# A change to a kernel

A Trainium2 kernel in Tile. Each change is traced through the code before it is run; then its result is given, and at the end why.

## The inputs

From the reference program:

~~~python
D_MODEL = 1024
BATCH = 1
SEQ = 256
DEPTH = 1
DEC_BATCH = 1
DEC_SEQ = 2048
PAST_LEN = 128
GRID_W = 64
WIN_ROWS = 8
WIN_COLS = 16
NA_HEADS = 8
NA_HEAD_DIM = D_MODEL // 16
NA_WIDTH = NA_HEADS * NA_HEAD_DIM
F_GROUPS = 8
F_GROUP_DIM = D_MODEL // 16
F_WIDTH = F_GROUPS * F_GROUP_DIM
MIX_WIDTH = NA_WIDTH + F_WIDTH
IN_WIDTH = 4 * NA_WIDTH + 2 * F_WIDTH
Q_BLOCK_COLS = 16
N_COL_BLOCKS = GRID_W // Q_BLOCK_COLS
K_SLAB_COLS = 2 * Q_BLOCK_COLS
RMS_EPS = 1e-6
NEG_INF = -1e30
kernel_name = 'hybrid_na_fourier_encoder'
_drawn_inputs = setup_inputs
def setup_inputs(seed: int = 0) -> dict:
    key = jax.random.key(seed)
    ks = jax.random.split(key, 12)
    f32 = jnp.float32
    nrm = lambda k, shp: jax.random.normal(k, shp, f32)
    return {
        'x_prompt': nrm(ks[0], (BATCH, SEQ, D_MODEL)),
        'x_sample': nrm(ks[1], (DEC_BATCH, DEC_SEQ, D_MODEL)),
        'w_in': nrm(ks[2], (DEPTH, D_MODEL, IN_WIDTH)) * D_MODEL ** -0.5,
        'rpb': nrm(ks[3], (DEPTH, NA_HEADS, 2 * WIN_ROWS - 1, 2 * WIN_COLS - 1)) * 0.5,
        'w_fourier': nrm(ks[4], (DEPTH, F_WIDTH, F_WIDTH)) * F_WIDTH ** -0.5,
        'b_fourier': nrm(ks[5], (DEPTH, F_WIDTH)) * 0.01,
        'g_pre': 1.0 + 0.1 * nrm(ks[6], (DEPTH, D_MODEL)),
        'g_na': 1.0 + 0.1 * nrm(ks[7], (DEPTH, NA_WIDTH)),
        'g_f': 1.0 + 0.1 * nrm(ks[8], (DEPTH, F_WIDTH)),
        'w_out': nrm(ks[9], (DEPTH, MIX_WIDTH, D_MODEL)) * MIX_WIDTH ** -0.5,
        'g_post': 1.0 + 0.1 * nrm(ks[10], (DEPTH, D_MODEL)),
    }
def setup_inputs(seed=0):
    import zlib
    import numpy as np
    out = dict(_drawn_inputs(seed))
    spreads = {}
    factors = {'b_fourier': 7.811}
    for name, (base, spread) in spreads.items():
        noise = np.random.default_rng([zlib.crc32(name.encode()), seed]).standard_normal(out[name].shape)
        drawn = base * np.exp(spread * noise) if base else spread * noise
        out[name] = __import__('jax').numpy.asarray(drawn.astype(out[name].dtype))
    for name, factor in factors.items():
        out[name] = (out[name] * factor).astype(out[name].dtype)
    return out
~~~

## The kernel

This version passes the check below.

~~~python
from collections import deque
from contextlib import ExitStack
import numpy as np
import concourse.bacc as bacc
import concourse.bass as bass
import concourse.tile as tile
from concourse import mybir
from concourse.bass_utils import run_bass_kernel_spmd
F32 = mybir.dt.float32
F32R = mybir.dt.float32r
I32 = mybir.dt.int32
AF = mybir.ActivationFunctionType
ALU = mybir.AluOpType
PSUM = bass.MemoryType.PSUM
DRAM = bass.MemoryType.DRAM
TP, TS = 256, 2048
T = TP + TS
D = 1024
KC = 8
NA = 512
EPS = 1e-6
BIG = 1e30
NCOL = 1154
NG = 9
ORDER = [0, 1, 8, 2, 3, 4, 5, 6, 7]
LAG = 3
FS = 9
FN = 5
YB = 3
FR = 4
AS = 12
AR = 14
WS0 = 1
WB = 2
EB = 4
MEND = 108
MAN = {mybir.EngineType.Activation, mybir.EngineType.DVE, mybir.EngineType.Pool, mybir.EngineType.SP}
def constants():
    c = {}
    c["ident"] = np.eye(128, dtype=np.float32)
    n1 = np.arange(128)
    f1 = np.zeros((128, 128))
    for k1 in range(64):
        f1[:, 2 * k1] = np.cos(2 * np.pi * ((k1 * n1) % 128) / 128)
        f1[:, 2 * k1 + 1] = np.sin(2 * np.pi * ((k1 * n1) % 128) / 128) if k1 else (-1.0) ** n1
    c["f1"] = f1
    nrm = 1.0 / np.sqrt(2048 * 64)
    n2 = np.arange(16)
    d = np.zeros((128, 16, 128))
    for g in range(16):
        for kl in range(4):
            k1 = 4 * g + kl
            for k2 in range(16):
                if k1:
                    k = k1 + 128 * k2
                elif k2 < 8:
                    k = 128 * k2
                else:
                    k = 64 + 128 * (k2 - 8)
                co = np.cos(2 * np.pi * ((n2 * k) % 2048) / 2048) * nrm
                si = np.sin(2 * np.pi * ((n2 * k) % 2048) / 2048) * nrm
                ca = k2 * 4 + kl
                cb = 64 + ca
                r0 = (kl * 2) * 16 + n2
                r1 = (kl * 2 + 1) * 16 + n2
                if k1:
                    d[r0, g, ca] = co
                    d[r1, g, ca] = -si
                    d[r0, g, cb] = si
                    d[r1, g, cb] = co
                else:
                    r = r0 if k2 < 8 else r1
                    d[r, g, ca] = co
                    d[r, g, cb] = si
    c["d2"] = d
    dn = np.zeros((128, 2))
    dn[:16, 0] = ((-1.0) ** n2) * nrm
    c["dnyq"] = dn
    n = np.arange(256)[:, None]
    k = np.arange(129)[None, :]
    ang = 2 * np.pi * ((n * k) % 256) / 256
    f256 = np.concatenate([np.cos(ang), np.sin(ang)], axis=1) / np.sqrt(256 * 64)
    c["f256"] = f256.reshape(2, 128, 258).transpose(1, 0, 2)
    j = np.arange(64)
    a64 = 2 * np.pi * ((j[:, None] * j[None, :]) % 64) / 64
    cs = np.zeros((128, 2, 128))
    for b in range(2):
        s = slice(64 * b, 64 * b + 64)
        cs[s, 0, s] = np.cos(a64)
        cs[s, 1, s] = np.sin(a64)
    c["cs"] = cs
    cm = np.zeros((128, 2, 40))
    for p in range(128):
        cc = 31 - p % 32
        for b in range(2):
            qc = 32 * b + cc
            ws = min(max(qc - 8, 0), 48)
            kc = 24 * b + np.arange(40)
            cm[p, b] = np.where((kc >= ws) & (kc < ws + 16), 0.0, BIG)
    c["cmask"] = cm.reshape(128, 80)
    rm = np.zeros((128, 11))
    for p in range(128):
        rr = p // 32
        i = np.arange(11)
        rm[p] = np.where((i - rr >= 0) & (i - rr < 8), 0.0, BIG)
    c["rmask"] = rm
    return {k: np.ascontiguousarray(v.astype(np.float32)) for k, v in c.items()}
def layout(inp):
    a = {}
    x = np.concatenate([inp["x_prompt"].reshape(TP, D), inp["x_sample"].reshape(TS, D)], 0)
    a["xn"] = x
    a["xt"] = x.reshape(18, 128, KC, 128).transpose(0, 3, 2, 1)
    w = inp["w_in"][0].reshape(KC, 128, 6, 512)
    q, k, v, za, u, zf = [w[:, :, i] for i in range(6)]
    a["wvu"] = np.stack([m[:, :, h * 256:(h + 1) * 256].reshape(2, 4, 128, 256).transpose(0, 2, 1, 3)
                         for m in (v, u) for h in range(2)])
    a["wz"] = np.stack([m[:, :, h * 128:(h + 1) * 128].transpose(1, 0, 2) for m in (zf, za, k, q) for h in range(4)])
    rpb = inp["rpb"][0]
    rp = np.zeros((4, 8, 12, 79), rpb.dtype)
    for rr in range(4):
        rp[rr, :, :, 24:55] = rpb[:, 3 - rr:15 - rr, :]
    a["rp"] = rp.reshape(4, 96, 79)
    a["wf"] = inp["w_fourier"][0].reshape(4, 128, 512).transpose(1, 0, 2)
    a["bf"] = inp["b_fourier"][0].reshape(4, 128).T
    a["gpre"] = inp["g_pre"][0].reshape(KC, 128).T
    a["gmix"] = np.concatenate([inp["g_na"][0], inp["g_f"][0]]).reshape(8, 128).T
    a["wo"] = inp["w_out"][0].reshape(2, 4, 128, D)
    a["gpost"] = inp["g_post"][0].reshape(1, D)
    return {k: np.ascontiguousarray(v) for k, v in a.items()}
def pbc(ap, n=128):
    return bass.AP(tensor=ap.tensor, offset=ap.offset, ap=[[0, n]] + [list(d) for d in ap.ap[1:]])
def newton(nc, y, s, t):
    if y.shape[-1] == 1:
        nc.vector.scalar_tensor_tensor(out=t, in0=y, scalar=s, in1=y, op0=ALU.mult, op1=ALU.mult)
    else:
        nc.vector.tensor_tensor(out=t, in0=y, in1=y, op=ALU.mult)
        nc.vector.tensor_tensor(out=t, in0=t, in1=s, op=ALU.mult)
    nc.vector.tensor_scalar(t, t, -0.5, 1.5, ALU.mult, ALU.add)
def rsqrt_act(nc, pool, dst, ssum, n, scale):
    s = pool.tile([128, n], F32, tag="rs", name="rs")
    nc.vector.tensor_scalar(s, ssum, scale, EPS, ALU.mult, ALU.add)
    y = pool.tile([128, n], F32, tag="ry", name="ry")
    nc.scalar.activation(y, s, AF.Sqrt)
    nc.vector.reciprocal(y, y)
    t = pool.tile([128, n], F32, tag="rt", name="rt")
    newton(nc, y, s, t)
    nc.vector.tensor_tensor(out=dst, in0=y, in1=t, op=ALU.mult)
def rsqrt_dve(nc, pool, dst, ssum, n, scale):
    s = pool.tile([128, n], F32, tag="ds", name="ds")
    nc.vector.tensor_scalar(s, ssum, scale, EPS, ALU.mult, ALU.add)
    i = pool.tile([128, n], I32, tag="di", name="di")
    nc.vector.tensor_scalar(i, s.bitcast(I32), 1, None, ALU.logical_shift_right)
    nc.vector.tensor_scalar(i, i, -1, 0x5F3759DF, ALU.mult, ALU.add)
    y = i.bitcast(F32)
    t = pool.tile([128, n], F32, tag="dt", name="dt")
    for k in range(3):
        newton(nc, y, s, t)
        o = dst if k == 2 else pool.tile([128, n], F32, tag="dy%d" % k, name="dy")
        nc.vector.tensor_tensor(out=o, in0=y, in1=t, op=ALU.mult)
        y = o
def mm3(nc, out, lh, ll, rh, rl, first, last):
    nc.tensor.matmul(out, lh, rh, start=first, stop=False)
    nc.tensor.matmul(out, lh, rl, start=False, stop=False)
    nc.tensor.matmul(out, ll, rh, start=False, stop=last)
def build(tc, A, O):
    nc = tc.nc
    es = ExitStack()
    es.enter_context(tc.manual_schedule(engines={mybir.EngineType.PE}))
    cst = es.enter_context(tc.tile_pool(name="cst", bufs=1))
    dr = es.enter_context(tc.tile_pool(name="dr", bufs=1, space=DRAM))
    qD = dr.tile([4, 2, 64, 2, T], F32, name="qD")
    kD = dr.tile([4, 2, 64, 2, T], F32, name="kD")
    vD = dr.tile([2, 36, 32, 512], F32, name="vD")
    zD = dr.tile([2, 512, T], F32, name="zD")
    ZD = dr.tile([128, 16, 512], F32, name="ZD")
    uD = dr.tile([TP, 512], F32, name="uD")
    invD = dr.tile([1, T], F32, name="invD")
    sD = dr.tile([1, T], F32, name="sD")
    oD = dr.tile([T, D], F32, name="oD")
    yD = dr.tile([2, 4, 128, T], F32, name="yD")
    woD = dr.tile([2, 2, 4, 128, D], F32, name="woD")
    ident = cst.tile([128, 128], F32, name="ident")
    ones = cst.tile([128, 1], F32, name="ones")
    nc.vector.memset(ones, 1.0)
    gpre = cst.tile([128, KC], F32, name="gpre")
    gpq = cst.tile([128, KC], F32, name="gpq")
    gmix = cst.tile([128, KC], F32, name="gmix")
    bfs = cst.tile([128, 4], F32, name="bfs")
    invt = cst.tile([128, 18], F32, name="invt")
    invu = cst.tile([128, 16], F32, name="invu")
    invf = cst.tile([128, 18], F32, name="invf")
    inva = cst.tile([128, 18], F32, name="inva")
    dnyq = cst.tile([128, 2], F32, name="dnyq")
    cm = cst.tile([128, 2, 40], F32, name="cm")
    rmask = cst.tile([128, 11], F32, name="rmask")
    pf = ExitStack()
    gp = pf.enter_context(tc.tile_pool(name="gp", bufs=NG))
    ph = ExitStack()
    st = ph.enter_context(tc.tile_pool(name="st", bufs=2))
    hp = ph.enter_context(tc.tile_pool(name="hp", bufs=1))
    ps = ph.enter_context(tc.tile_pool(name="psA", bufs=5, space=PSUM))
    hH = hp.tile([128, KC, T], F32R, name="hH")
    hL = hp.tile([128, KC, T], F32R, name="hL")
    inv_bc = hp.tile([128, T], F32, name="inv_bc")
    def gt(shape, dtype, name):
        return gp.tile(shape, dtype, tag="g", name=name)
    def load(shape, src, name):
        t = gt(shape, F32, name)
        nc.sync.dma_start(t, src)
        return t
    def split(raw, shape, g, eng):
        eng.tensor_tensor(out=raw, in0=raw, in1=g.unsqueeze(2).to_broadcast(shape), op=ALU.mult)
        wh = gt(shape, F32R, "wh")
        nc.scalar.copy(wh, raw)
        wl = gt(shape, F32R, "wl")
        nc.vector.tensor_tensor(out=wl, in0=raw, in1=wh.bitcast(F32), op=ALU.subtract)
        return wh, wl
    WS = [128, 4, 256]
    def load_vu(i):
        return [load(WS, A["wvu"][i, j], "wr") for j in range(2)]
    def split_vu(raws, eng):
        return [split(raws[j], WS, gpre[:, 4 * j:4 * j + 4], eng) for j in range(2)]
    def xload(c):
        return load([128, KC, 128], A["xt"][c], "xr")
    raws = [load(WS, A["wvu"][0, 0], "wr")]
    nc.sync.dma_start(gpre, A["gpre"])
    xs = [xload(0)]
    raws.append(load(WS, A["wvu"][0, 1], "wr"))
    xs.append(xload(1))
    w = []
    for j in range(2):
        wh = gt(WS, F32R, "wh")
        wl = gt(WS, F32R, "wl")
        w.append((wh, wl))
    def split0(j):
        wh, wl = w[j]
        for k in range(4):
            g = gpre[:, 4 * j + k:4 * j + k + 1]
            nc.scalar.activation(wh[:, k], raws[j][:, k], AF.Copy, scale=g)
            nc.vector.scalar_tensor_tensor(out=wl[:, k], in0=raws[j][:, k], scalar=g, in1=wh[:, k].bitcast(F32),
                                           op0=ALU.mult, op1=ALU.subtract)
    split0(0)
    def proj_tok(out, cols, w):
        for k in range(KC):
            wh, wl = w[k // 4]
            mm3(nc, out, hH[:, k, cols], hL[:, k, cols], wh[:, k % 4, :], wl[:, k % 4, :], k == 0, k == KC - 1)
    def v_mm(t, w):
        p = ps.tile([128, 256], F32, tag="mm", name="pv")
        proj_tok(p, slice(t * 128, t * 128 + 128), w)
        return p
    def v_out(t, half, p):
        o = st.tile([128, 512], F32, tag="f", name="vo", bufs=3)
        nc.scalar.activation(o[:, :256], p, AF.Copy, scale=invt[:, t:t + 1])
        for r in range(2):
            nc.sync.dma_start(vD[:, 2 * t + r, :, half * 256:half * 256 + 256], o[64 * r:64 * r + 64, :256])
    f1 = st.tile([128, 128], F32, name="f1", bufs=1)
    f1h = st.tile([128, 128], F32R, name="f1h", bufs=1)
    f1l = st.tile([128, 128], F32R, name="f1l", bufs=1)
    for c in range(18):
        cs = slice(c * 128, c * 128 + 128)
        xr = xs[c]
        nc.scalar.copy(hH[:, :, cs], xr)
        (nc.gpsimd if c % 2 else nc.vector).tensor_tensor(out=hL[:, :, cs], in0=xr, in1=hH[:, :, cs].bitcast(F32),
                                                          op=ALU.subtract)
        if c == 0:
            split0(1)
        if True:
            nc.scalar.activation(xr, xr, AF.Square)
        else:
            nc.gpsimd.tensor_tensor(out=xr, in0=xr, in1=xr, op=ALU.mult)
        sq = st.tile([128, 128], F32, tag="sq", name="sq")
        nc.vector.tensor_reduce(out=sq, in_=xr.rearrange("p k t -> p t k"), axis=mybir.AxisListType.X, op=ALU.add)
        if c < 16:
            xs.append(xload(c + 2))
        if c == 16:
            raws = load_vu(1)
        vp = v_mm(c, w)
        if c % 2 == 0:
            psq, vp0 = sq, vp
        else:
            pst = ps.tile([128, 2], F32, tag="st", name="pst", bufs=1)
            nc.tensor.matmul(pst[:, 0:1], psq, ones, start=True, stop=True)
            nc.tensor.matmul(pst[:, 1:2], sq, ones, start=True, stop=True)
            rsqrt_act(nc, st, invt[:, c - 1:c + 1], pst, 2, 1.0 / D)
            v_out(c - 1, 0, vp0)
            v_out(c, 0, vp)
        if c == 7:
            for t, n in ((ident, "ident"), (gmix, "gmix"), (bfs, "bf"), (dnyq, "dnyq"), (rmask, "rmask"), (f1, "f1")):
                nc.sync.dma_start(t, A[n])
            nc.sync.dma_start(cm, A["cmask"].rearrange("p (b x) -> p b x", b=2))
            nc.vector.tensor_scalar(gpq, gpre, -0.125, None, ALU.mult)
            nc.scalar.copy(f1h, f1)
            nc.vector.tensor_tensor(out=f1l, in0=f1, in1=f1h.bitcast(F32), op=ALU.subtract)
    nc.sync.dma_start(invD.rearrange("o (t p) -> p (o t)", p=128), invt)
    nc.sync.dma_start(invu, invD[0:1, TP:].rearrange("o (p n) -> p (o n)", n=16))
    nc.sync.dma_start(inv_bc, pbc(invD[0:1, :]))
    w = split_vu(raws, nc.gpsimd)
    raws = load_vu(2)
    for t in range(18):
        v_out(t, 1, v_mm(t, w))
    pend = []
    def u_stage1(n2, half, uh, ul):
        pz = ps.tile([128, 256], F32, tag="pz", name="pz", bufs=2)
        mm3(nc, pz, f1h, f1l, uh[:, :256], ul[:, :256], True, True)
        z = st.tile([128, 512], F32, tag="f", name="z", bufs=3)
        nc.vector.tensor_copy(z[:, :256], pz)
        nc.sync.dma_start(ZD[:, n2, half * 256:half * 256 + 256], z[:, :256])
    BS = [128, KC, 128]
    for half in range(2):
        w = split_vu(raws, nc.gpsimd)
        if half == 0:
            raws = load_vu(3)
        hs = slice(half * 256, half * 256 + 256)
        for t in range(2):
            p = ps.tile([128, 256], F32, tag="mm", name="pu")
            proj_tok(p, slice(t * 128, t * 128 + 128), w)
            o = st.tile([128, 512], F32, tag="f", name="uo", bufs=3)
            nc.scalar.activation(o[:, :256], p, AF.Copy, scale=invt[:, t:t + 1])
            nc.sync.dma_start(uD[t * 128:t * 128 + 128, hs], o[:, :256])
        for n2 in range(16):
            p = ps.tile([128, 256], F32, tag="mm", name="pu")
            proj_tok(p, slice(TP + n2, T, 16), w)
            uf = st.tile([128, 512], F32, tag="f", name="uf", bufs=3)
            nc.scalar.activation(uf[:, :256], p, AF.Copy, scale=invu[:, n2:n2 + 1])
            uh = st.tile([128, 512], F32R, tag="fh", name="uh", bufs=2)
            nc.scalar.copy(uh[:, :256], uf[:, :256])
            ul = st.tile([128, 256], F32R, tag="ul", name="ul", bufs=1)
            nc.vector.tensor_tensor(out=ul, in0=uf[:, :256], in1=uh[:, :256].bitcast(F32), op=ALU.subtract)
            if pend:
                u_stage1(*pend.pop())
            pend.append((n2, half, uh, ul))
        if half == 1:
            nraw = load(BS, A["wz"][0], "wr")
            nw = split(nraw, BS, gpre, nc.gpsimd)
    u_stage1(*pend.pop())
    CH = [slice(0, 256)] + [slice(TP + 512 * i, TP + 512 * i + 512) for i in range(4)]
    for b in range(16):
        kind, blk = divmod(b, 4)
        wh, wl = nw
        if b < 15:
            nw = split(load(BS, A["wz"][b + 1], "wr"), BS, gpq if b + 1 >= 12 else gpre, nc.gpsimd)
        hf, c = divmod(b // 2, 4)
        if b % 2 == 0:
            wraw = load([128, D], A["wo"][hf, c], "wr")
        else:
            g = gmix[:, hf * 4 + c:hf * 4 + c + 1]
            oh = gt([128, D], F32R, "wh")
            nc.scalar.activation(oh, wraw, AF.Copy, scale=g)
            ol = gt([128, D], F32R, "wl")
            nc.vector.scalar_tensor_tensor(out=ol, in0=wraw, scalar=g, in1=oh.bitcast(F32), op0=ALU.mult,
                                           op1=ALU.subtract)
            nc.sync.dma_start(woD[hf, 0, c], oh.bitcast(F32))
            nc.sync.dma_start(woD[hf, 1, c], ol.bitcast(F32))
        rows = slice(blk * 128, blk * 128 + 128)
        for cs in CH:
            n = cs.stop - cs.start
            p = ps.tile([128, 512], F32, tag="mm", name="pz")
            for k in range(KC):
                mm3(nc, p[:, :n], wh[:, k, :], wl[:, k, :], hH[:, k, cs], hL[:, k, cs], k == 0, k == KC - 1)
            f = st.tile([128, 512], F32, tag="f", name="f", bufs=3)
            if kind < 3:
                nc.vector.tensor_tensor(out=f[:, :n], in0=p[:, :n], in1=inv_bc[:, cs], op=ALU.mult)
            else:
                nat = lambda a, i: a.rearrange("p (a r b c) -> p a r b c", r=4, b=2, c=32)[:, :, :, i, :]
                for i in range(2):
                    nc.vector.tensor_tensor(
                        out=f[:, :n].rearrange("p (a b r c) -> p a b r c", b=2, r=4, c=32)[:, :, i, :, ::-1],
                        in0=nat(p[:, :n], i), in1=nat(inv_bc[:, cs], i), op=ALU.mult)
            if kind < 2:
                nc.scalar.activation(f[:, :n], f[:, :n], AF.Silu)
                nc.sync.dma_start(zD[kind, rows, cs], f[:, :n])
            else:
                dst = kD if kind == 2 else qD
                fh = st.tile([128, 512], F32R, tag="fh", name="fh", bufs=2)
                nc.scalar.copy(fh[:, :n], f[:, :n])
                nc.gpsimd.tensor_tensor(out=f[:, :n].bitcast(F32R), in0=f[:, :n], in1=fh[:, :n].bitcast(F32),
                                        op=ALU.subtract)
                for i, src in enumerate((fh[:, :n].bitcast(F32), f[:, :n])):
                    nc.sync.dma_start(dst[blk, i, :, :, cs].rearrange("d h t -> h d t"), src)
    def load_z(gq):
        r = []
        for j in range(2):
            z = gt([128, 2, 512], F32, "zg")
            for i in range(2):
                g8 = (gq * 4 + 2 * j + i) * 8
                nc.sync.dma_start(z[:, i, :], ZD[g8:g8 + 8].rearrange("o n c -> (o n) c"))
            r += [z[:, 0, :], z[:, 1, :]]
        return r
    def load_d(j):
        return load([128, 8, 128], A["d2"][:, 8 * j:8 * j + 8, :], "d2")
    zgs = [load_z(0)]
    d2 = [load_d(0)]
    zgs.append(load_z(1))
    d2.append(load_d(1))
    ph.close()
    kp0 = es.enter_context(tc.tile_pool(name="kp0", bufs=1, side="right"))
    tp = es.enter_context(tc.tile_pool(name="tp", bufs=1, side="right"))
    jl = es.enter_context(tc.tile_pool(name="jl", bufs=3, side="right"))
    pq_ = ExitStack()
    sqp = pq_.enter_context(tc.tile_pool(name="sqp", bufs=1, side="right"))
    sqs = sqp.tile([128, T], F32, name="sqs")
    ab = pf.enter_context(tc.tile_pool(name="ab", bufs=1))
    pss = es.enter_context(tc.tile_pool(name="psS", bufs=2, space=PSUM))
    ptb = [pss.tile([128, 512], F32, name=f"ptb{i}", bufs=1) for i in range(2)]
    for x in ptb:
        nc.vector.memset(x, 0.0)
    p2 = ExitStack()
    ps = p2.enter_context(tc.tile_pool(name="psF", bufs=3, space=PSUM))
    pg = ExitStack()
    sm = pg.enter_context(tc.tile_pool(name="smF", bufs=1))
    f256 = sm.tile([128, 2, 258], F32, name="f256")
    nc.sync.dma_start(f256, A["f256"])
    up = sm.tile([128, 2, 512], F32, name="up")
    nc.sync.dma_start(up, uD.rearrange("(t p) c -> p t c", p=128))
    cs2 = sm.tile([128, 2, 128], F32, name="cs2")
    nc.sync.dma_start(cs2, A["cs"])
    wf = sm.tile([128, 4, 512], F32, name="wf")
    nc.sync.dma_start(wf, A["wf"])
    AB = []
    for c in range(4):
        th = ab.tile([128, 2, NCOL], F32R, name=f"abh{c}")
        tl = ab.tile([128, 2, NCOL], F32R, name=f"abl{c}")
        AB.append((th, tl))
    def split_ps(dh, dl, src):
        nc.scalar.copy(dh, src)
        nc.vector.tensor_tensor(out=dl, in0=src, in1=dh.bitcast(F32), op=ALU.subtract)
    def stage2(gq, zg, c):
        th, tl = AB[c]
        p = ps.tile([128, 4, 128], F32, tag="b", name="pab")
        for g in range(4):
            nc.tensor.matmul(p[:, g, :], zg[g][:, c * 128:c * 128 + 128], d2[gq // 2][:, (gq % 2) * 4 + g, :],
                             start=True, stop=True)
        for m in range(2):
            src = p[:, :, m * 64:m * 64 + 64].rearrange("p g (k l) -> p g k l", l=4)
            v = lambda a: a[:, m, :1024].rearrange("p (k q g l) -> p q g k l", k=16, q=4, g=4)[:, gq]
            split_ps(v(th), v(tl), src)
        if gq == 0:
            p = ps.tile([128, 2], F32, tag="a", name="pny")
            nc.tensor.matmul(p, zg[0][:, c * 128:c * 128 + 128], dnyq, start=True, stop=True)
            split_ps(th[:, :, 1024:1025], tl[:, :, 1024:1025], p.unsqueeze(2))
        if gq == 2:
            p = ps.tile([128, 2, 129], F32, tag="a", name="pup")
            for t in range(2):
                nc.tensor.matmul(p.rearrange("p m n -> p (m n)"), up[:, t, c * 128:c * 128 + 128], f256[:, t, :],
                                 start=t == 0, stop=t == 1)
            split_ps(th[:, :, 1025:1154], tl[:, :, 1025:1154], p)
    PQ = []
    def pq(m):
        th, tl = [], []
        for c in range(4):
            if c % 2 == 0:
                h = gt([128, 2, 512], F32R, "pqh")
                l = gt([128, 2, 512], F32R, "pql")
            p = ps.tile([128, 512], F32, tag="a", name="ppq")
            nc.tensor.matmul(p, cs2[:, m, :], wf[:, c, :], start=True, stop=True)
            split_ps(h[:, c % 2, :], l[:, c % 2, :], p)
            th.append(h[:, c % 2, :])
            tl.append(l[:, c % 2, :])
        PQ.append((th, tl))
    for gq in range(4):
        for c in range(4):
            stage2(gq, zgs[gq], c)
        if gq < 2:
            zgs.append(load_z(gq + 2))
        if gq == 2:
            pq(0)
    pq(1)
    pg.close()
    p2.close()
    pss = es.enter_context(tc.tile_pool(name="psS2", bufs=2, space=PSUM))
    ps = pf.enter_context(tc.tile_pool(name="psY", bufs=2, space=PSUM))
    def load_k(pool, pr, nq=4):
        kk, jobs = [], []
        n = 2 * T // nq
        for i in range(2):
            t = pool.tile([128, 2, T], F32R, tag="k%d" % i, name="kt")
            kk.append(t.rearrange("p h (r c) -> p h r c", c=64))
            for q in range(nq):
                src = kD[pr, i].rearrange("d h t -> d (h t)")[:, q * n:q * n + n]
                src = bass.AP(tensor=src.tensor, offset=src.offset, ap=[[0, 2]] + [list(x) for x in src.ap])
                dst = t.rearrange("p h t -> p (h t)")[:, q * n:q * n + n].bitcast(F32)
                jobs.append((dst, src))
        return kk, jobs
    def load_t(pr):
        tt = tp.tile([128, 2, 2, 480], F32, tag="tt", name="tt")
        jobs = []
        R = A["rp"]
        for b in range(2):
            for rr in range(4):
                src = bass.AP(tensor=R.tensor, offset=R.offset + (rr * 96 + pr * 24) * 79 + (8 if b == 0 else 0),
                              ap=[[1, 32], [79, 24], [1, 40]])
                jobs.append((tt[32 * rr:32 * rr + 32, b].rearrange("p h (i x) -> p (h i) x", x=40), src))
        return tt, jobs
    def mask_t(tt, b, h):
        v = tt[:, b, h].rearrange("p (i x) -> p i x", x=40)
        nc.gpsimd.tensor_tensor(out=v, in0=cm[:, b].unsqueeze(1).to_broadcast([128, 12, 40]), in1=v,
                                op=ALU.subtract)
    def mask_i(ti, tt, b, h):
        nc.gpsimd.tensor_tensor(out=ti[:, b, h].rearrange("p (i x) -> p i x", x=40),
                                in0=tt[:, b, h, :440].rearrange("p (i x) -> p i x", x=40),
                                in1=rmask.unsqueeze(2).to_broadcast([128, 11, 40]), op=ALU.add)
    vmain = {}
    def get_v(pr, key):
        if (pr, key) not in vmain:
            t = jl.tile([128, 2, 128], F32, tag="vm", name="vm", bufs=6)
            blk = key % 9
            nc.sync.dma_start(t, vD[:, 4 * blk:4 * blk + 4, :, pr * 128:pr * 128 + 128]
                              .rearrange("b r c e -> (r c) b e"))
            vmain[pr, key] = t
        return vmain[pr, key]
    def units_of(pr):
        units = []
        for rb in ORDER:
            if rb == 0:
                g = dict(k0=0, nr=4, t0=4, blks=[0])
            elif rb == 1:
                g = dict(k0=4, nr=8, t0=4, blks=[1, 2])
            elif rb == 8:
                g = dict(k0=28, nr=8, t0=0, blks=[7 + 9, 8 + 9])
            else:
                g = dict(k0=4 * rb - 4, nr=11, t0=0, blks=[rb - 1, rb, rb + 1])
            g["rb"] = rb
            g["pr"] = pr
            for b in range(2):
                for h in range(2):
                    units.append((g, b, h))
        return units
    def prep(g):
        rb, pr = g["rb"], g["pr"]
        cs = slice(pr * 128, pr * 128 + 128)
        ts = slice(rb * 256, rb * 256 + 256)
        q = jl.tile([128, 2, 256], F32R, tag="q", name="q", bufs=3)
        nc.sync.dma_start(q.bitcast(F32), qD[pr, :, :, :, ts].rearrange("i d h t -> (i d) h t"))
        g["q"] = q
        g["v"] = [get_v(pr, x) for x in g["blks"]]
        ve = jl.tile([88, 2, 128], F32, tag="ve", name="ve", bufs=3)
        for b in range(2):
            c0 = 0 if b == 0 else 24
            nc.sync.dma_start(ve[:8 * g["nr"], b, :], vD[1 - b, g["k0"]:g["k0"] + g["nr"], c0:c0 + 8, cs])
        g["ve"] = ve
        za = jl.tile([128, 256], F32, tag="za", name="za", bufs=3)
        nc.sync.dma_start(za, zD[1, cs, ts])
        g["za"] = za
    U = [units_of(pr) for pr in range(4)]
    knext, jobs = load_k(kp0, 0, 2)
    for d, x in jobs:
        nc.sync.dma_start(d, x)
    ttn, jobs = load_t(0)
    tin = tp.tile([128, 2, 2, 440], F32, tag="ti", name="ti")
    for d, x in jobs:
        nc.sync.dma_start(d, x)
    for b in range(2):
        for h in range(2):
            mask_t(ttn, b, h)
            mask_i(tin, ttn, b, h)
    prep(U[0][0][0])
    prep(U[0][4][0])
    pg = ExitStack()
    sm = pg.enter_context(tc.tile_pool(name="smY", bufs=2))
    sqy = pq_.enter_context(tc.tile_pool(name="sqy", bufs=1, side="right"))
    m0 = sm.tile([128, 1], F32, name="m0", bufs=1)
    for e in range(4):
        Y = sqy.tile([128, T], F32, tag="Y", name="Y", bufs=1)
        for ti in range(3):
            n = 386 if ti == 2 else 384
            cs = slice(384 * ti, 384 * ti + n)
            p1 = ps.tile([128, 512], F32, tag="a", name="py1")
            p2 = ps.tile([128, 512], F32, tag="b", name="py2")
            es_ = slice(e * 128, e * 128 + 128)
            for m, p in ((0, p1), (1, p2)):
                for c in range(4):
                    mm3(nc, p[:, :n], PQ[m][0][c][:, es_], PQ[m][1][c][:, es_],
                        AB[c][0][:, m, cs], AB[c][1][:, m, cs], c == 0, c == 3)
            t1 = sm.tile([128, 386], F32, tag="t1", name="t1", bufs=3)
            nc.scalar.activation(t1[:, :n], p1[:, :n], AF.Identity, bias=bfs[:, e:e + 1])
            if e == 0 and ti == 0:
                nc.scalar.activation(m0, t1[:, 0:1], AF.Exp, scale=0.0)
            def comb(out, sl, op, view=None):
                a, b = t1[:, sl], p2[:, sl]
                if view is not None:
                    a, b = view(a), view(b)
                nc.vector.tensor_tensor(out=out, in0=a, in1=b, op=op)
            nk = 4 if ti == 2 else 6
            k20 = 6 * ti
            v3 = lambda a: a.rearrange("p (k l) -> p k l", l=64)
            l0 = 1 if ti else 0
            Y3 = Y[:, TP:].rearrange("p (k l) -> p k l", l=128)
            comb(Y3[:, k20:k20 + nk, l0:64], slice(0, nk * 64), ALU.subtract, lambda a: v3(a)[:, :, l0:64])
            kend = 15 - k20 - nk
            comb(Y3[:, 15 - k20:kend if kend >= 0 else None:-1, 127:64:-1], slice(0, nk * 64), ALU.add,
                 lambda a: v3(a)[:, :, 1:64])
            Yt = Y[:, TP:].rearrange("p (k l) -> p k l", l=64)
            col = lambda a: a.rearrange("p (k l) -> p k l", l=64)[:, :, 0:1]
            if ti == 0:
                comb(Yt[:, 30:20:-2, 0:1], slice(64, 384), ALU.add, col)
            elif ti == 1:
                comb(Yt[:, 12:16:2, 0:1], slice(0, 128), ALU.subtract, col)
                comb(Yt[:, 20:16:-2, 0:1], slice(0, 128), ALU.add, col)
                comb(Yt[:, 1:9:2, 0:1], slice(128, 384), ALU.subtract, col)
                comb(Yt[:, 31:23:-2, 0:1], slice(128, 384), ALU.add, col)
            else:
                comb(Yt[:, 9:17:2, 0:1], slice(0, 256), ALU.subtract, col)
                comb(Yt[:, 23:15:-2, 0:1], slice(0, 256), ALU.add, col)
                comb(Y[:, TP + 1024:TP + 1025], slice(256, 257), ALU.subtract)
                comb(Y[:, 0:129], slice(257, 386), ALU.subtract)
                comb(Y[:, 255:128:-1], slice(258, 385), ALU.add)
        nc.sync.dma_start(yD[1, e], Y)
        for i in range(3):
            ts = slice(i * 768, i * 768 + 768)
            if e == 0:
                nc.scalar.activation(sqs[:, ts], Y[:, ts], AF.Square)
            elif e < 3:
                sq = sm.tile([128, 768], F32, tag="sqf", name="sqf", bufs=2)
                nc.scalar.activation(sq, Y[:, ts], AF.Square)
                nc.gpsimd.tensor_tensor(out=sqs[:, ts], in0=sqs[:, ts], in1=sq, op=ALU.add)
    pg.close()
    pf.close()
    ET = mybir.EngineType
    order = ExitStack()
    order.enter_context(tc.manual_schedule(engines=MAN))
    pt = ExitStack()
    jp = pt.enter_context(tc.tile_pool(name="jp", bufs=2))
    sm = pt.enter_context(tc.tile_pool(name="smA", bufs=2))
    ps = pt.enter_context(tc.tile_pool(name="psT", bufs=1, space=PSUM))
    ysq = sm.tile([128, T], F32, name="ysq", bufs=1)
    wo1 = sm.tile([128, 2, 4, D], F32R, name="wo1", bufs=1)
    gpb = sm.tile([128, D], F32, name="gpb", bufs=1)
    def f_norm(j):
        if j == 0:
            fn.append(ps.tile([128, 128], F32, tag="pv", name="pna", bufs=2))
        for t in range(6 * j, 6 * j + 6):
            for x, y in enumerate((sqs, Y)):
                nc.tensor.matmul(fn[0][:, t:t + 1], y[:, t * 128:t * 128 + 128], ones, start=x == 0, stop=x == 1)
        if j == 2:
            rsq_ops(invf, fn[0][:, :18], 18, 1.0 / 512, None)
    tiles = [{"t": t, "half": 1} for t in range(18)]
    tiles += [{"t": 2 * rb + j, "half": 0} for rb in ORDER for j in range(2)]
    for a, b in zip(tiles, tiles[1:]):
        a["next"], b["prev"] = b, a
    def ys_load(d):
        t, half = d["t"], d["half"]
        ts = slice(t * 128, t * 128 + 128)
        n = 4 if half else 3
        d["raw"] = sm.tile([128, 4, 128], F32, tag="yr", name="yr")
        nc.sync.dma_start(d["raw"][:, :n], yD[half, :n, :, ts].rearrange("c p t -> p c t"))
        if half:
            d["z"] = sm.tile([128, 4, 128], F32, tag="yz", name="yz", bufs=1)
            nc.sync.dma_start(d["z"], zD[0, :, ts].rearrange("(c p) t -> p c t", p=128))
    def ys_mul(d):
        if d["half"]:
            nc.gpsimd.tensor_tensor(out=d["raw"], in0=d["raw"], in1=d["z"], op=ALU.mult)
    def ys_split(d):
        n = 4 if d["half"] else 3
        h = sm.tile([128, 4, 128], F32R, tag="yh", name="yh")
        l = sm.tile([128, 4, 128], F32R, tag="yl", name="yl")
        d["h"], d["l"] = h, l
        nc.scalar.copy(h[:, :n], d["raw"][:, :n])
        nc.vector.tensor_tensor(out=l[:, :n], in0=d["raw"][:, :n], in1=h[:, :n].bitcast(F32), op=ALU.subtract)
        if "last" in d:
            ys_last(d)
    def ys_last(d):
        h, l, src = d["h"], d["l"], d["last"]
        nc.scalar.copy(h[:, 3], src)
        nc.vector.tensor_tensor(out=l[:, 3], in0=src, in1=h[:, 3].bitcast(F32), op=ALU.subtract)
    def ox_load(d):
        t = d["t"]
        tr = slice(t * 128, t * 128 + 128)
        d["of"] = sm.tile([128, D], F32, tag="of", name="of2")
        nc.sync.dma_start(d["of"], oD[tr, :])
        d["xt"] = sm.tile([128, D], F32, tag="xt", name="xt")
        nc.sync.dma_start(d["xt"], A["xn"][tr, :])
    def f_evac(d, n, p):
        t = d["t"]
        if n == 0:
            d["o"] = sm.tile([128, D], F32, tag="xt", name="ofs")
        o = d["o"]
        ns = slice(n * 512, n * 512 + 512)
        if n:
            nc.scalar.activation(o[:, ns], p, AF.Copy, scale=invf[:, t:t + 1])
            nc.sync.dma_start(oD[t * 128:t * 128 + 128, :], o)
        else:
            nc.vector.tensor_scalar(o[:, ns], p, invf[:, t:t + 1], None, ALU.mult)
    def a_norm(rb):
        p = ps.tile([128, 128], F32, tag="pv", name="pna", bufs=2)
        for j in range(2):
            t = 2 * rb + j
            nc.tensor.matmul(p[:, j:j + 1], ysq[:, t * 128:t * 128 + 128], ones, start=True, stop=True)
        rsq_ops(inva[:, 2 * rb:2 * rb + 2], p[:, :2], 2, 1.0 / 512, None)
        dq.append(lambda: normed.add(rb))
    def a_evac(d, n, p):
        t = d["t"]
        tr = slice(t * 128, t * 128 + 128)
        if n == 0:
            d["sa"] = sm.tile([128, 4], F32, tag="sa", name="sa")
        of, xt, sa = d["of"], d["xt"], d["sa"]
        ns = slice(n * 512, n * 512 + 512)
        nc.vector.scalar_tensor_tensor(out=of[:, ns], in0=p, scalar=inva[:, t:t + 1], in1=of[:, ns],
                                       op0=ALU.mult, op1=ALU.add)
        jk = sm.tile([128, 512], F32, tag="jk", name="jk", bufs=1)
        nc.scalar.activation(jk, of[:, ns], AF.Square, accum_out=sa[:, n:n + 1])
        nc.gpsimd.tensor_tensor(out=of[:, ns], in0=of[:, ns], in1=gpb[:, ns], op=ALU.mult)
        if n == 0:
            d["open"] = True
            dq.append(lambda: nc.vector.tensor_scalar(sa[:, 2:3], sa[:, 0:1], 1.0 / D, EPS, ALU.mult, ALU.add))
        else:
            rsq_ops(sa[:, 3:4], sa[:, 1:2], 1, 1.0 / D, sa[:, 2:3])
            for x in range(2):
                dq.append(lambda x=x: a_out(d, x))
    def a_out(d, x):
        t = d["t"]
        tr = slice(t * 128, t * 128 + 128)
        of, xt, sa = d["of"], d["xt"], d["sa"]
        ns = slice(512 * x, 512 * x + 512)
        if True:
            nc.vector.scalar_tensor_tensor(out=xt[:, ns], in0=of[:, ns], scalar=sa[:, 3:4], in1=xt[:, ns],
                                           op0=ALU.mult, op1=ALU.add)
            nc.sync.dma_start(O["yo"][tr, ns], xt[:, ns])
        if x:
            del d["open"]
    fq = deque((d, n) for d in tiles for n in range(2))
    cur = []
    dq = deque()
    normed = set()
    fn = []
    an = []
    def dstep(k=2):
        while k and dq:
            dq.popleft()()
            k -= 1
    def rsq_ops(dst, ssum, n, scale, add):
        V = nc.vector
        c = {}
        def first():
            c["s"] = sm.tile([128, n], F32, tag="ds%d" % n, name="ds")
            c["i"] = sm.tile([128, n], I32, tag="di%d" % n, name="di")
            c["t"] = sm.tile([128, n], F32, tag="dt%d" % n, name="dt")
            c["y"] = c["i"].bitcast(F32)
            if n == 1:
                V.scalar_tensor_tensor(out=c["s"], in0=ssum, scalar=scale, in1=add, op0=ALU.mult, op1=ALU.add)
            else:
                V.tensor_scalar(c["s"], ssum, scale, EPS, ALU.mult, ALU.add)
        def half_step(k):
            y, s, t = c["y"], c["s"], c["t"]
            if k == 0:
                if n == 1:
                    V.scalar_tensor_tensor(out=t, in0=y, scalar=s, in1=y, op0=ALU.mult, op1=ALU.mult)
                else:
                    V.tensor_tensor(out=t, in0=y, in1=y, op=ALU.mult)
            elif k == 1:
                V.tensor_tensor(out=t, in0=t, in1=s, op=ALU.mult)
            elif k == 2:
                V.tensor_scalar(t, t, -0.5, 1.5, ALU.mult, ALU.add)
            else:
                o = dst if k == 4 else sm.tile([128, n], F32, tag="dy%d" % n, name="dy")
                V.tensor_tensor(out=o, in0=y, in1=t, op=ALU.mult)
                c["y"] = o
        if n == 1:
            dq.append(first)
        else:
            first()
        dq.append(lambda: V.tensor_scalar(c["i"], c["s"].bitcast(I32), 1, None, ALU.logical_shift_right))
        dq.append(lambda: V.tensor_scalar(c["i"], c["i"], -1, 0x5F3759DF, ALU.mult, ALU.add))
        for r in range(3):
            for k in (0, 2, 3 + (r == 2)) if n == 1 else (0, 1, 2, 3 + (r == 2)):
                dq.append(lambda k=k: half_step(k))
    def fill(k):
        while k > 0:
            if not cur:
                if not fq:
                    return
                d, n = fq[0]
                if n == 0 and not d["half"] and "last" not in d:
                    return
                fq.popleft()
                e = d.get("next")
                if n == 0 and e:
                    ys_mul(e)
                    if "next" in e:
                        ys_load(e["next"])
                elif e:
                    ys_split(e)
                    dstep()
                    if not e["half"]:
                        while "open" in d["prev"]:
                            dstep()
                        ox_load(e)
                cur.append([d, n, 0, ps.tile([128, 512], F32, tag="po", name="po", bufs=2)])
            d, n, j, p = cur[0]
            half, t = d["half"], d["t"]
            ns = slice(n * 512, n * 512 + 512)
            c, x = divmod(j, 3)
            wh, wl = WO[half]
            lh = d["l"] if x == 2 else d["h"]
            rh = wl if x == 1 else wh
            nc.tensor.matmul(p, lh[:, c], rh[:, c, ns], start=j == 0, stop=j == 11)
            k -= 1
            cur[0][2] += 1
            if j == 11:
                cur.pop()
                while not half and t // 2 not in normed:
                    dstep()
                (f_evac if half else a_evac)(d, n, p)
    cnt = [0]
    def scores(u):
        g, b, h = u["g"], u["b"], u["h"]
        nr = g["nr"]
        n = nr * 40
        kh, kl = KK[u["pr"]]
        s = pss.tile([128, 440], F32, tag="s", name="s", bufs=2)
        ql = g["q"][:, h, 128 * b:128 * b + 128]
        ks = (slice(None), h, slice(g["k0"], g["k0"] + nr), slice(24 * b, 24 * b + 40))
        nc.tensor.matmul(s[:, :n], ql, kh[ks], start=True, stop=False)
        nc.tensor.matmul(s[:, :n], ql, kl[ks], start=False, stop=True)
        w = jp.tile([128, 440], F32, tag="w", name="w", bufs=WB)
        m = jp.tile([128, 4], F32, tag="m", name="m", bufs=4)
        tv = TI[u["pr"]][:, b, h, :] if nr == 11 else TT[u["pr"]][:, b, h, g["t0"] * 40:g["t0"] * 40 + n]
        nc.vector.tensor_tensor_reduce(out=w[:, :n], in0=s[:, :n], in1=tv, scale=1.0, scalar=3.0e38,
                                       op0=ALU.add, op1=ALU.min, accum_out=m[:, 0:1])
        dstep()
        nc.scalar.activation(w[:, :n], w[:, :n], AF.Exp, bias=m[:, 0:1], scale=-1.0, accum_out=m[:, 1:2])
        u["w"], u["m"] = w, m
    def soft(u):
        w, m, nr = u["w"], u["m"], u["g"]["nr"]
        n = nr * 40
        nc.vector.reciprocal(m[:, 2:3], m[:, 1:2])
        dstep()
        e = jp.tile([128, 440], F32, tag="e", name="e", bufs=EB)
        w3 = w[:, :n].rearrange("p (i x) -> p i x", x=40)
        nm = nr * 32
        x0, xe = (0, 32) if u["b"] == 0 else (8, 0)
        nc.gpsimd.tensor_scalar(e[:, :nm].rearrange("p (i x) -> p i x", x=32), w3[:, :, x0:x0 + 32],
                                m[:, 2:3], 1.0, ALU.mult, ALU.mult)
        nc.gpsimd.tensor_scalar(e[:, nm:n].rearrange("p (i x) -> p i x", x=8), w3[:, :, xe:xe + 8],
                                m[:, 2:3], 1.0, ALU.mult, ALU.mult)
        u["e"] = e
    def chunks(g):
        nr = g["nr"]
        res = []
        for j, v in enumerate(g["v"]):
            res.append((128 * j, min(128, nr * 32 - 128 * j), v))
        res.append((nr * 32, nr * 8, g["ve"]))
        return res
    def transp(u):
        p = ptb[cnt[0] % 2]
        ch = chunks(u["g"])
        for j, (c0, nk, v) in enumerate(ch):
            nc.tensor.transpose(p[:nk, j * 128:j * 128 + 128], u["e"][:, c0:c0 + nk], ident)
        o = jp.tile([128, 512], F32, tag="pt", name="pt", bufs=4)
        n = len(ch) * 128
        if cnt[0] % 2 or (u["pr"] == 3 and cnt[0] % 8):
            nc.scalar.copy(o[:, :n], p[:, :n])
        else:
            nc.vector.tensor_copy(o[:, :n], p[:, :n])
        dstep()
        cnt[0] += 1
        u["pt"] = o
    def pv(u0, u1):
        g, b, pr = u1["g"], u1["b"], u1["pr"]
        p = ps.tile([128, 128], F32, tag="pv", name="pv", bufs=2)
        ch = chunks(g)
        for j, (c0, nk, v) in enumerate(ch):
            for h, u in ((0, u0), (1, u1)):
                hs = slice(64 * h, 64 * h + 64)
                nc.tensor.matmul(p[hs, :], v[:nk, b, hs], u["pt"][:nk, j * 128:j * 128 + 128],
                                 start=j == 0, stop=j == len(ch) - 1)
        rb = g["rb"]
        r3 = lambda a: a.rearrange("p (r c) -> p r c", c=64)[:, :, 32 * b:32 * b + 32]
        ts = slice(rb * 256, rb * 256 + 256)
        p3 = p.rearrange("p (r c) -> p r c", c=32)[:, :, ::-1]
        if b == 0:
            g["y"] = jp.tile([128, 256], F32, tag="y", name="y", bufs=YB)
        nc.vector.tensor_tensor(out=r3(g["y"]), in0=p3, in1=r3(g["za"]), op=ALU.mult)
        dstep()
        if pr == 0:
            nc.scalar.activation(r3(ysq[:, ts]), p3, AF.Square)
        else:
            sq = jp.tile([128, 4, 32], F32, tag="sqa", name="sqa", bufs=2)
            nc.scalar.activation(sq, p3, AF.Square)
            nc.gpsimd.tensor_tensor(out=r3(ysq[:, ts]), in0=r3(ysq[:, ts]), in1=sq, op=ALU.add)
        if b == 1:
            if pr < 3:
                nc.sync.dma_start(yD[0, pr, :, ts], g["y"])
            else:
                for d in tiles[18:]:
                    if d["t"] // 2 == rb:
                        d["last"] = g["y"][:, (d["t"] % 2) * 128:(d["t"] % 2) * 128 + 128]
                        if "h" in d:
                            ys_last(d)
                an.append(rb)
    UU = [dict(pr=pr, g=g, b=b, h=h) for pr in range(4) for g, b, h in U[pr]]
    NU = len(UU) // 4
    WO = {1: (wo1[:, 0], wo1[:, 1])}
    KK = {0: knext}
    TT, TI = {0: ttn}, {0: tin}
    jobs, tjobs = [], []
    for s in range(len(UU) + LAG + 2):
        pr, i = divmod(s, NU)
        if s < len(UU):
            u = UU[s]
            if s + 8 < len(UU) and u["b"] == 0 and u["h"] == 0:
                prep(UU[s + 8]["g"])
        if pr < 3:
            if i == (9 if pr == 0 else 4):
                if pr == 0:
                    pq_.close()
                    kp1 = pt.enter_context(tc.tile_pool(name="kp1", bufs=1, side="right"))
                KK[pr + 1], jobs = load_k(kp0 if pr % 2 else kp1, pr + 1, 8)
            if jobs and (i % 2 == 1 or pr == 0 and i in (10, 12)):
                nc.sync.dma_start(*jobs.pop(0))
            if i == 13:
                TT[pr + 1], tjobs = load_t(pr + 1)
            if tjobs and i % 2 == 0:
                nc.sync.dma_start(*tjobs.pop(0))
        if pr == 0 and WS0 <= i < WS0 + 4:
            for x in range(2):
                nc.sync.dma_start(wo1[:, x, i - WS0].bitcast(F32), woD[1, x, i - WS0])
        if s == 0:
            ys_load(tiles[0])
        if s == FS - 2:
            ys_mul(tiles[0])
            ys_load(tiles[1])
        if s == FS - 1:
            ys_split(tiles[0])
        if s == MEND:
            order.close()
        if s == 3 * NU:
            kt = [kp0.tile([128, 2, T], F32R, tag="k%d" % x, name="kt") for x in range(2)]
            WO[0] = [k.rearrange("p h t -> p (h t)")[:, :4 * D].rearrange("p (c n) -> p c n", c=4) for k in kt]
            nc.sync.dma_start(gpb, pbc(A["gpost"]))
        if pr == 3 and i < 4:
            for x in range(2):
                nc.sync.dma_start(WO[0][x][:, i].bitcast(F32), woD[0, x, i])
        if s < len(UU):
            scores(u)
        if 0 < s <= len(UU):
            soft(UU[s - 1])
        if pr == 0 and FN - 4 <= i < FN - 1:
            ts = slice((i + 4 - FN) * 768, (i + 5 - FN) * 768)
            nc.scalar.activation(Y[:, ts], Y[:, ts], AF.Square)
        if pr == 0 and FN <= i < FN + 3:
            f_norm(i - FN)
        if an:
            a_norm(an.pop())
        if s >= FS:
            fill(FR if s < 3 * NU + AS else AR)
        j = s - LAG
        if 0 <= j < len(UU):
            transp(UU[j])
        j = s - LAG - 1
        if 0 <= j < len(UU) and UU[j]["h"] == 1:
            pv(UU[j - 1], UU[j])
        if s == FS:
            dstep(99)
        if pr < 3 and 31 <= i < 35:
            mask_t(TT[pr + 1], (i - 31) // 2, (i - 31) % 2)
        if 0 < pr < 4 and i in (2, 4, 6, 8):
            if i == 2:
                TI[pr] = tp.tile([128, 2, 2, 440], F32, tag="ti", name="ti")
            x = i // 2 - 1
            mask_i(TI[pr], TT[pr], x // 2, x % 2)
    if an:
        a_norm(an.pop())
    while fq or cur:
        fill(12)
    dstep(99)
    pt.close()
    es.close()
def kernel(**inputs):
    arrays = {**layout({k: np.asarray(v) for k, v in inputs.items()}), **constants()}
    nc = bacc.Bacc("TRN2", target_bir_lowering=False, num_devices=1)
    A = {k: nc.dram_tensor(k, v.shape, mybir.dt.from_np(v.dtype), kind="ExternalInput").ap()
         for k, v in arrays.items()}
    O = {"yo": nc.dram_tensor("yo", (T, D), F32, kind="ExternalOutput").ap()}
    with tile.TileContext(nc) as tc:
        build(tc, A, O)
    r = run_bass_kernel_spmd(nc, [arrays], core_ids=[0])
    y = np.asarray(r.results[0]["yo"])
    return y[:TP].reshape(1, TP, D), y[TP:].reshape(1, TS, D)
~~~

## The check

Each version is built for the chip and then run in the instruction-level simulator with its race detector on. The run must end, and the outputs must be finite and agree with the reference within bounds. A version can fail by a data race, a semaphore race, a deadlock, NaN or inf, wrong values, a read of memory that it has not written, or a refusal by the build. The simulator fills memory that was never written with NaN and refuses most reads of bytes that still belong to an earlier tile. Tile gives a tile its slot at its first write; tiles of one tag take their slots in the order in which the code first writes them, while other ready work may be reordered; a deadlock over slots is found when the kernel is built.

## Change 1, to the kernel above

~~~diff
--- before.py
+++ after.py
@@ -25,13 +25,14 @@
 ORDER = [0, 1, 8, 2, 3, 4, 5, 6, 7]
 LAG = 3
 FS = 9
-FN = 5
+FN = 7
 YB = 3
 FR = 4
 AS = 12
 AR = 14
 WS0 = 1
-WB = 2
+PB = 3
+WB = 3
 EB = 4
 MEND = 108
 MAN = {mybir.EngineType.Activation, mybir.EngineType.DVE, mybir.EngineType.Pool, mybir.EngineType.SP}
@@ -629,8 +630,7 @@
         if j == 0:
             fn.append(ps.tile([128, 128], F32, tag="pv", name="pna", bufs=2))
         for t in range(6 * j, 6 * j + 6):
-            for x, y in enumerate((sqs, Y)):
-                nc.tensor.matmul(fn[0][:, t:t + 1], y[:, t * 128:t * 128 + 128], ones, start=x == 0, stop=x == 1)
+            nc.tensor.matmul(fn[0][:, t:t + 1], sqs[:, t * 128:t * 128 + 128], ones, start=True, stop=True)
         if j == 2:
             rsq_ops(invf, fn[0][:, :18], 18, 1.0 / 512, None)
     tiles = [{"t": t, "half": 1} for t in range(18)]
@@ -845,7 +845,7 @@
         ch = chunks(u["g"])
         for j, (c0, nk, v) in enumerate(ch):
             nc.tensor.transpose(p[:nk, j * 128:j * 128 + 128], u["e"][:, c0:c0 + nk], ident)
-        o = jp.tile([128, 512], F32, tag="pt", name="pt", bufs=4)
+        o = jp.tile([128, 512], F32, tag="pt", name="pt", bufs=PB)
         n = len(ch) * 128
         if cnt[0] % 2 or (u["pr"] == 3 and cnt[0] % 8):
             nc.scalar.copy(o[:, :n], p[:, :n])
@@ -900,12 +900,12 @@
             if s + 8 < len(UU) and u["b"] == 0 and u["h"] == 0:
                 prep(UU[s + 8]["g"])
         if pr < 3:
-            if i == (9 if pr == 0 else 4):
+            if i == (FN + 3 if pr == 0 else 4):
                 if pr == 0:
                     pq_.close()
                     kp1 = pt.enter_context(tc.tile_pool(name="kp1", bufs=1, side="right"))
                 KK[pr + 1], jobs = load_k(kp0 if pr % 2 else kp1, pr + 1, 8)
-            if jobs and (i % 2 == 1 or pr == 0 and i in (10, 12)):
+            if jobs and (i % 2 == 1 or pr == 0 and i > 20):
                 nc.sync.dma_start(*jobs.pop(0))
             if i == 13:
                 TT[pr + 1], tjobs = load_t(pr + 1)
@@ -919,8 +919,6 @@
         if s == FS - 2:
             ys_mul(tiles[0])
             ys_load(tiles[1])
-        if s == FS - 1:
-            ys_split(tiles[0])
         if s == MEND:
             order.close()
         if s == 3 * NU:
@@ -934,9 +932,14 @@
             scores(u)
         if 0 < s <= len(UU):
             soft(UU[s - 1])
+        if s == FS - 1:
+            ys_split(tiles[0])
         if pr == 0 and FN - 4 <= i < FN - 1:
             ts = slice((i + 4 - FN) * 768, (i + 5 - FN) * 768)
             nc.scalar.activation(Y[:, ts], Y[:, ts], AF.Square)
+        if pr == 0 and FN - 3 <= i < FN:
+            ts = slice((i + 3 - FN) * 768, (i + 4 - FN) * 768)
+            nc.vector.tensor_tensor(out=sqs[:, ts], in0=sqs[:, ts], in1=Y[:, ts], op=ALU.add)
         if pr == 0 and FN <= i < FN + 3:
             f_norm(i - FN)
         if an:
@@ -949,7 +952,7 @@
         j = s - LAG - 1
         if 0 <= j < len(UU) and UU[j]["h"] == 1:
             pv(UU[j - 1], UU[j])
-        if s == FS:
+        if s == FN + 3:
             dstep(99)
         if pr < 3 and 31 <= i < 35:
             mask_t(TT[pr + 1], (i - 31) // 2, (i - 31) % 2)
~~~

### Trace

1. Hunks in order.
 - Constants: `FN` 5→7, new `PB = 3`, `WB` 2→3.
 - `f_norm`: one matmul per column from `sqs`, `start=True, stop=True`, into `fn[0]` (PSUM tag `pv`, 2 slots).
 - `transp`: tag `pt` goes from 4 slots to `PB`.
 - Main loop: `pq_.close()`, `kp1` and the K load for pair 1 move from i=9 to `FN + 3` = 10, and the job condition changes.
 - `ys_split(tiles[0])` moves behind `scores` and `soft` at s=8.
 - A new vector add `sqs += Y` runs on chunks of 768 columns.
 - `dstep(99)` moves from s=9 to s=10.

2. Are the new names and moved bytes written first? `PB` is a module constant, read inside `transp`. `Y` is the last tile of the e loop (e=3). `sqs` holds squares of e=0 (`activation(sqs[:, ts], ..., AF.Square)`) plus e=1 and e=2 through the Pool add. All three 768-column chunks are covered, so 2304 columns are written.

3. Timing of square and add with FN=7. Square: `FN - 4 <= i < FN - 1` gives i=3,4,5 with chunk `i + 4 - 7` = 0,1,2. Add: `FN - 3 <= i < FN` gives i=4,5,6 with chunk `i + 3 - 7` = 0,1,2. Each chunk is squared one trip before it is added. At i=4 the two statements touch chunk 1 (square) and chunk 0 (add), which are disjoint. The in-place square also follows the `yD[1, e]` DMA that reads raw `Y`; that hazard is on the same tile, and Tile places the wait. No chunk is squared or added twice.

4. Does `f_norm` still compute the same sum? Before, each column got sqs·ones + Y²·ones. Now it gets (sqs+Y²)·ones. The calls are at i=7,8,9 with j=0,1,2: columns 0–5, 6–11, 12–17. The first reads sqs columns 0–767, added at i=4; the last reads 1536–2303, added at i=6. Every matmul has `start=True`, which per the Trainium skill's PSUM page clears the has_written bits of the bank and not its data, so earlier columns survive: none needs to accumulate later. All 18 columns that `rsq_ops` reads are written.

5. Legality of the added vector instruction: two SBUF fp32 inputs, [128, 768], both starting at partition 0, output onto in0 at identical addresses. Both inputs start in the same quadrant, so the hang described on the VectorE page does not arise.

6. PSUM tag `pv`, 2 slots. `pv()` runs at s=j+4 for odd j: s=5,7,9. The `fn` tile is now first written at s=7, before pv at s=7. Sequence: pv5 in slot 0, fn in slot 1, pv7 in slot 0, and then pv9. Could pv7 be stuck? It needs pv5 released, by the vector multiply and the scalar Square emitted at s=5; these depend only on earlier work. Could pv9 be stuck behind fn? fn's only reader is `first()`, called at once for n=18 inside f_norm(2) at s=9, and `pv` comes later in that trip. In the manual vector queue that read precedes everything pv9 feeds. No cycle forms here.

7. Is `invf` ready for `f_evac`? `fill` starts at s=9 with 4 matmuls per trip: 4 at s=9, 8 at s=10, and the twelfth at s=11, where `f_evac` reads `invf`. rsq_ops queues 2 shifts/affines plus 3×4 half steps = 14 entries at s=9. transp and pv pop four there; s=10 pops more and `dstep(99)` empties the rest after fill. The final `k == 4` writes `invf` by the end of s=10, one trip before its reader is traced. Had the drain come after s=11's fill, the read would be unwritten; it does not.

8. `pq_.close()` at i=10: the last access of `sqs` is f_norm(2) at i=9, and of `Y` the add at i=6. Both are emitted before the close, and the deferred entries touch only `ds18`, `di18`, `dt18`, `dy18`. `kp1` takes the freed right-hand space. Its first DMA is at i=11 and waits on PE work of s=9, which waits on no later SP DMA. SP is in manual order, so a blocked DMA holds the later ones, but the blocker is already-issued work.

9. K jobs: `load_k(..., 8)` gives 16. Pops for pair 0: i=11,13,15,17,19 are 5, then each of i=21..31 is 11, total 16, complete at i=31. Is i=10 a pop? 10 is even and not above 20, so no. KK[1] is first read by scores at s=36, complete. Had the list remained at s=36+4, it would have been overwritten; it is empty. Pairs 1 and 2: odd i from 5 to 35 is 16 pops, complete. The `tt` jobs at even i=14..28 interleave on SP; TT[0] is last read by units 0–11 (rb 0, 1, 8), so they do not wait on anything late.

10. `pt` with three slots. Tile j is written at s=j+3, read by pv at s=j+4 (odd j) or s=j+5 (even j). Tile j takes tile j−3's slot.
 - j=3: tile 0 is read by pv(0,1) at s=5, write at s=6.
 - j=4: tile 1 is read at s=5, write at s=7.
 - j=5: tile 2 is read at s=7, write at s=8.
 - j=143, the last: tile 140 is read at s=145, write at s=146.
 At an even j, tiles j−2 and j−1 are still live while j is written: exactly three. Two slots would close a cycle; three do not. Past MEND=108 the copies may be reordered, but first writes of the tag keep code order and PE stays manual, so each slot wait still points backward.

11. `w` with three slots: written by scores(s), last read by soft in trip s+1, so two live at most. Space in `jp`: +1760 bytes for w, −2048 for pt, a net decrease.

12. `ys_split(tiles[0])` at s=8 after scores: its source was multiplied at s=7, and `h`/`l` are first read by fill at s=9. The `yr` slot is wanted again by tiles[2] at s=9, after the split read it. `ys_mul(tiles[1])` at s=9 finds its load from s=7. In order.

13. Weighing. The tightest places are the three-slot `pt` rotation and the closing of `pq_` over `sqs`; the first closes with `pv(UU[j - 1], UU[j])` at least one trip before each reuse, the second with f_norm(2) at i=9 ahead of the close at i=10. The riskiest new access is the in-place vector add on `sqs`, closed by its i=4..6 window lying between the squares and `FN <= i`. No fault is found; the forecast is that the version passes.

Verdict before the run: it passes the check (chance of passing: 91 in 100).

### Result

The version passed the check.

## Why change 1 passed

A near version read memory that it had not written, or went out of bounds:

~~~text
RuntimeError: Attempt to read data for sbuf tensor invf_82 (id: 14) accessed memory that's uninitialized
~~~

From that version to this one:

~~~diff
--- before.py
+++ after.py
@@ -26,5 +26,5 @@
 LAG = 3
 FS = 9
-FN = 9
+FN = 7
 YB = 3
 FR = 4
~~~

The place that could most easily break is the hand-off of `invf` through the queue `dq` to `f_evac`. `fill` starts at `if s >= FS:` with four matmuls a trip. Its twelfth matmul comes at s=11, and `f_evac` then reads `invf[:, t:t + 1]`. No line in the `half` path of `fill` empties the queue before that read.

`FN = 7` keeps this right. `f_norm(2)` runs at i=9 and `rsq_ops` queues 2 + 3·4 = 14 entries. Trip 9 pops four (`transp`, `pv`). Trip 10 pops six (`scores`, `soft`, `transp`), and `if s == FN + 3: dstep(99)` removes the last four. The final half step, which writes `invf`, is therefore emitted in trip 10.

The near version differs only by `FN = 9`. There `f_norm(2)` runs at i=11, directly before that trip's `fill`. None of the 14 entries has been emitted when `f_evac` reads, and the drain moves to s=12. The message names exactly this tensor, `invf_82`, as uninitialized.

The deciding rule comes from the code: a deferred write exists only once its `dq` entry is popped, so it must be popped before the reader is emitted. The message confirms it.

On a chip. No chip run of this version is shown, and a pass in the simulator leaves that open.

The trace in hindsight. Step 7 decided it: 14 entries queued at s=9, the reader at s=11, and the last write by the end of s=10. Those numbers recount correctly. Step 7 also holds one false claim: "Had the drain come after s=11's fill, the read would be unwritten". Four entries remain after `transp` at s=10, and `scores` and `soft` pop two each at s=11, before `fill`. With FN=7 they would empty the queue without the drain. The near version fails because the entries are queued too late, at i=11. Step 8 says that the deferred entries touch only the `ds18`, `di18`, `dt18` and `dy18` tiles, but the last of them writes `invf`; that tile lies in `cst`, so the conclusion about `pq_` stands. Step 10's remark that two `pt` slots "would close a cycle" is not borne out by the code. With two slots the copy of tile j would wait for the matmuls of `pv` on tiles j−2 and j−1, and those matmuls need only copies made earlier, while `transp(j)` on the PE writes `ptb` and does not wait for the `pt` slot. The pass settles for the checker the three `pt` slots of step 10, the `pv` slots of step 6 and the closing of `pq_` in step 8.

To carry over. When a change moves the trip at which deferred writes are queued, count the entries, the pops before the first reader, and the trip of that reader, including the order of calls inside that trip.
